# A change to a kernel

A Trainium2 kernel in raw Bass. Each change is traced through the code before it is run; then its result is given, and at the end why.

## The inputs

From the reference program:

~~~python
D_MODEL = 1024
BATCH = 1
SEQ = 2048
DEPTH = 1
CTX_LEN = 256
GRID_W = 64
D_MIX = D_MODEL
HEAD_DIM = 64
D_POOL = D_MIX // 4
D_RWKV = (D_MIX - D_POOL) // 2
D_HGRN = D_MIX - D_POOL - D_RWKV
POOL_WINDOWS = (2, 4, 8, 16)
N_POOL_GROUPS = len(POOL_WINDOWS)
POOL_GROUP = D_POOL // N_POOL_GROUPS
H_RWKV = D_RWKV // HEAD_DIM
H_HGRN = D_HGRN // HEAD_DIM
LORA_W = 64
LORA_A = 64
N_DIR = 2
HGRN_CHUNK = 32
D_RWKV_IN = 3 * D_RWKV + N_DIR * (LORA_W + LORA_A)
D_IN = D_POOL + D_RWKV_IN + 2 * D_HGRN + N_DIR * D_HGRN + D_MIX
ALPHA = float((2 * DEPTH) ** 0.25)
BETA = float((8 * DEPTH) ** -0.25)
LN_EPS = 1e-5
GN_EPS = 64e-5
RMS_EPS = 1e-6
DEPTH_2 = 2
INNER = D_MODEL
A_WIDTH = INNER // 2
B_WIDTH = INNER - A_WIDTH
B_HEADS = B_WIDTH // HEAD_DIM
B_KV_HEADS = B_HEADS // 4
KV_WIDTH = B_KV_HEADS * HEAD_DIM
CONV_WIDTH = 31
Q_BLOCK = 128
ROPE_THETA = 10000.0
C_WIDTH = INNER // 2
C_GROUPS = 4
C_GROUP_DIM = C_WIDTH // C_GROUPS
D_WIDTH = INNER - C_WIDTH
NA_ROWS = 8
def setup_inputs(seed=0):
    out = dict(first_inputs(seed))
    for name, value in second_inputs(seed + 1).items():
        if name != "x":
            out[name + "_2"] = value
    return out
def setup_inputs(seed=0):
    import zlib
    import numpy as np
    out = dict(_drawn_inputs(seed))
    spreads = {}
    factors = {'ctx': 3.826,
     'c_ctx': 3.764,
     'mod_b': 3.835,
     'pool_scale': 4.452,
     'rwkv_w_up': 3.406,
     'rwkv_a0': 8.0,
     'rwkv_gn_g': 7.727,
     'rwkv_gn_b': 8.0,
     'hgrn_norm_g': 7.279,
     'ln_b': 2.872,
     'ctx_2': 4.484,
     'ab_b_ada_2': 8.0,
     'ab_norm_g_2': 8.0,
     'ab_conv_b_2': 8.0,
     'ab_ln_g_2': 8.0,
     'ab_ln_b_2': 8.0,
     'ab_q_norm_g_2': 8.0,
     'ab_k_norm_g_2': 8.0,
     'cd_b_ada_2': 8.0,
     'cd_norm_g_2': 6.981,
     'cd_rpb_2': 8.0}
    for name, (base, spread) in spreads.items():
        noise = np.random.default_rng([zlib.crc32(name.encode()), seed]).standard_normal(out[name].shape)
        drawn = base * np.exp(spread * noise) if base else spread * noise
        out[name] = jnp.asarray(drawn.astype(out[name].dtype))
    for name, factor in factors.items():
        out[name] = (out[name] * factor).astype(out[name].dtype)
    return out
~~~

## The kernel

This version passes the check below. Parts that the changes do not touch are left out, as marked.

~~~python
from contextlib import ExitStack
import numpy as np
import concourse.bass as bass
from concourse import mybir
from concourse.alu_op_type import AluOpType as ALU
F32 = mybir.dt.float32
F32R = mybir.dt.float32r
ACT = mybir.ActivationFunctionType
AX = mybir.AxisListType.X
ds = bass.ds
P = 128
D = 1024
KT = D // P
SEQ = 2048
CTX = 256
T = SEQ + CTX
NT = 512
# ... lines 18 to 26 left out
    def sb(self, name, shape, dt=F32):
        return self.ctx.enter_context(self.nc.sbuf_tensor(f"{self.name}_{name}", list(shape), dt))
    def banks(self, n):
        return [self.ctx.enter_context(self.nc.psum_tensor(f"{self.name}_bank{i}", [P, NT], F32)) for i in range(n)]
    def sem(self, name):
        self.all_sems.append(self.nc.alloc_semaphore(f"{self.name}_{name}"))
        return self.all_sems[-1]
    def sems(self, name, n):
        return [self.sem(f"{name}{i}") for i in range(n)]
class Chain:
    def __init__(self, eng, sem):
        self.eng, self.sem, self.done, self.base, self.n = eng, sem, 0, 0, 0
    def body(self, i, per):
        self.per, self.base, self.n = per, self.done + i * per, 0
    def end(self, count):
        assert self.n == self.per, (self.n, self.per)
        self.done += count * self.per
        self.base, self.n = self.done, 0
# ... lines 45 to 58 left out
        ps = s.banks(2)
        cond_in, act_ready = s.sem("cond_in"), s.sem("act_ready")
        w_full, w_free = s.sems("w_full", 2), s.sems("w_free", 2)
        o_full, o_out = s.sems("o_full", 2), s.sems("o_out", 2)
# ... lines 63 to 108 left out
def split_high(eng, high, x):
    return eng.tensor_copy(high, x)
def split_low(eng, low, x, high):
    return eng.tensor_tensor(low, x, high.bitcast(F32), ALU.subtract)
def split_product(nc, out, lhs, rhs, start, stop):
    nc.tensor.matmul(out, lhs[0], rhs[0], start=start, stop=False)
    nc.tensor.matmul(out, lhs[0], rhs[1], start=False, stop=False)
    return nc.tensor.matmul(out, lhs[1], rhs[0], start=False, stop=stop)
def norm_project(nc, name, x_lat, x_ctx, mod, gain, w, out, groups, ident, eps):
# ... lines 118 to 120 left out
    with ExitStack() as ctx:
        s = Scope(nc, ctx, name)
        hT = [s.sb(f"hT_{part}", [P, KT, T], F32R) for part in ("high", "low")]
        with ExitStack() as ctx1:
# ... lines 125 to 132 left out
            ag = [s1.sb(f"ag{u}", [P, 2]) for u in range(2)]
            va = [s1.sb(f"va{u}", [P, 1]) for u in range(2)]
            sd = [s1.sb(f"sd{u}", [P, 1]) for u in range(2)]
            hf = [s1.sb(f"h{u}", [P, KT, P]) for u in range(2)]
            ps = s1.banks(4)
            split, high_ready, pool_turn = s1.sems("split", 2), s1.sems("high_ready", 2), s1.sem("pool_turn")
            aggr_turn = s1.sem("aggr_turn")
            const_in, fac_ready, chain = s1.sem("const_in"), s1.sem("fac_ready"), s1.sem("chain")
            x_full, xn_full = s1.sems("x_full", 2), s1.sems("xn_full", 2)
            var_ready, sd_ready = s1.sems("var_ready", 2), s1.sems("sd_ready", 2)
            tr_full, lo_free, hi_free = s1.sems("tr_full", 4), s1.sems("lo_free", 2), s1.sems("hi_free", 2)
            NCONST = 5 if gain is None else 6
            with nc.Block() as block:
# ... lines 146 to 175 left out
                def _(act):
                    act.wait_ge(const_in, 16 * NCONST)
                    act.wait_ge(fac_ready, 1)
                    for _, r, t0, rounds, before in SPANS:
                        with act.Fori(0, rounds) as i:
                            for u in range(2):
                                act.wait_ge(var_ready[u], i + before + 1)
                                nc.scalar.activation(sd[u][:], va[u][:], ACT.Sqrt).then_inc(sd_ready[u], 1)
                                act.wait_ge(tr_full[2 * u + 1], i + before + 1)
                                act.wait_ge(split[u], i + before)
                                for j in range(4):
                                    k = 4 + j
                                    e = nc.scalar.activation(hf[u][:, k, :],
                                                             ps[2 * u + 1][:, j * P:(j + 1) * P], ACT.Identity,
                                                             bias=mv[:, r, 0, k:k + 1], scale=fac[:, r, k:k + 1])
                                e.then_inc(hi_free[u], 1)
                @block.gpsimd
                def _(pool):
                    for _, _, t0, rounds, before in SPANS:
                        with pool.Fori(0, rounds) as i:
                            for u in range(2):
# ... lines 197 to 199 left out
                                pool.sem_inc(pool_turn, 1)
                                split_high(nc.gpsimd, hT[0][:, :, to], hf[u][:]).then_inc(high_ready[u], 1)
                                pool.wait_ge(high_ready[u], i + before + 1)
                                split_low(nc.gpsimd, hT[1][:, :, to], hf[u][:], hT[0][:, :, to]).then_inc(split[u], 1)
                @block.vector
                def _(dve):
                    link = Chain(dve, chain)
                    dve.wait_ge(const_in, 16 * NCONST)
                    if gain is None:
                        nc.vector.tensor_scalar(fac[:], mv[:, :, 1, :], 1.0, None, ALU.add).then_inc(fac_ready, 1)
# ... lines 210 to 215 left out
                    for _, r, t0, rounds, before in SPANS:
                        with dve.Fori(0, rounds) as i:
                            link.body(i, 6 if gain is None else 8)
                            for u in range(2):
                                dve.wait_ge(x_full[u], (i + before + 1) * 16)
# ... lines 221 to 223 left out
                                dve.sem_inc(aggr_turn, 1)
                                link(nc.vector.bn_aggr(ag[u][:], st[u][:]))
                                if gain is None:
                                    nc.vector.tensor_scalar(va[u][:], ag[u][:, 1:2], eps, None, ALU.add).then_inc(var_ready[u], 1)
                                else:
                                    link(nc.vector.scalar_tensor_tensor(va[u][:], ag[u][:, 0:1], ag[u][:, 0:1], ag[u][:, 1:2],
                                                                        ALU.mult, ALU.add))
                                    nc.vector.tensor_scalar(va[u][:], va[u][:], eps, None, ALU.add).then_inc(var_ready[u], 1)
                                dve.wait_ge(sd_ready[u], i + before + 1)
# ... lines 233 to 247 left out
        w_sb = [s.sb(f"w{u}", [P, KT, P]) for u in range(2)]
        w_part = [[s.sb(f"w{u}_{part}", [P, KT, P], F32R) for part in ("high", "low")] for u in range(2)]
        high_ready, w_split, w_used, pool_turn = s.sems("w_high_ready", 2), s.sems("w_split", 2), s.sems("w_used", 2), s.sem("pool_turn")
        o = [s.sb(f"o{u}", [P, T]) for u in range(2)]
        ps = s.banks(5)
        w_full, o_out = s.sems("w_full", 2), s.sems("o_out", 2)
        b_full, b_free = s.sems("b_full", 5), s.sems("b_free", 5)
        wv = w.rearrange("(k p) n -> p k n", p=P)
        def chunks(with_ctx):
            return list(enumerate(CHUNKS if with_ctx else CHUNKS[:-1]))
        def spans():
            by_slot, tiles, with_c = [0, 0], 0, 0
# ... lines 260 to 269 left out
        with nc.Block() as block:
            @block.sync
            def _(sp):
                for m0, slots, rounds, _, before, _, _ in spans():
                    with sp.Fori(0, rounds) as i:
                        for u in range(slots):
                            sp.wait_ge(w_split[u], i + before[u])
                            sp.dma_start(w_sb[u][:], wv[:, :, ds((i * slots + u + m0) * P, P)]).then_inc(w_full[u], 16)
            @block.gpsimd
            def _(pool):
                for _, slots, rounds, _, before, _, _ in spans():
                    with pool.Fori(0, rounds) as i:
                        for u in range(slots):
                            pool.wait_ge(w_full[u], (i + before[u] + 1) * 16)
                            pool.wait_ge(w_used[u], i + before[u])
                            pool.sem_inc(pool_turn, 1)
                            split_high(nc.gpsimd, w_part[u][0][:], w_sb[u][:]).then_inc(high_ready[u], 1)
                            pool.wait_ge(high_ready[u], i + before[u] + 1)
                            split_low(nc.gpsimd, w_part[u][1][:], w_sb[u][:], w_part[u][0][:]).then_inc(w_split[u], 1)
            @block.tensor
            def _(pe):
                for _, slots, rounds, with_ctx, before, tb, cb in spans():
                    with pe.Fori(0, rounds) as i:
                        for u in range(slots):
                            pe.wait_ge(w_split[u], i + before[u] + 1)
                            for c, (t0, n) in chunks(with_ctx):
                                pe.wait_ge(b_free[c], i * slots + u + (cb if c == 4 else tb))
                                for k in range(KT):
                                    mm = split_product(nc, ps[c][:, 0:n], [a[:, k, :] for a in w_part[u]], [a[:, k, t0:t0 + n] for a in hT],
                                                       k == 0, k == KT - 1)
                                mm.then_inc(b_full[c], 1)
                            pe.wait_ge(b_full[c], i * slots + u + 1 + (cb if c == 4 else tb))
                            pe.sem_inc(w_used[u], 1)
            def copy_out(eng, copy, i, u, slots, with_ctx, tb, cb, mine):
                for c, (t0, n) in chunks(with_ctx):
                    if c in mine:
                        eng.wait_ge(b_full[c], i * slots + u + 1 + (cb if c == 4 else tb))
                        copy(o[u][:, t0:t0 + n], ps[c][:, 0:n]).then_inc(b_free[c], 1)
            @block.vector
            def _(dve):
                for _, slots, rounds, with_ctx, before, tb, cb in spans():
                    with dve.Fori(0, rounds) as i:
                        for u in range(slots):
                            dve.wait_ge(o_out[u], (i + before[u]) * 16)
                            copy_out(dve, nc.vector.tensor_copy, i, u, slots, with_ctx, tb, cb, (0, 2, 4))
            @block.scalar
            def _(act):
                for m0, slots, rounds, with_ctx, before, tb, cb in spans():
                    with act.Fori(0, rounds) as i:
                        for u in range(slots):
                            act.wait_ge(o_out[u], (i + before[u]) * 16)
                            copy_out(act, nc.scalar.copy, i, u, slots, with_ctx, tb, cb, (1, 3))
                            for c, _ in chunks(with_ctx):
                                act.wait_ge(b_free[c], i * slots + u + 1 + (cb if c == 4 else tb))
                            width = T if with_ctx else SEQ
# ... lines 325 to 342 stand in the diff
        o = [s.sb(f"o{u}", [P, D]) for u in range(2)]
        st = [s.sb(f"st{u}", [P, 2, 6]) for u in range(2)]
        ag = [s.sb(f"ag{u}", [P, 2]) for u in range(2)]
# ... lines 346 to 485 stand in the diff
    WP = W + 2 * POOL_PAD
    with ExitStack() as ctx:
        s = Scope(nc, ctx, "pool")
        u = [s.sb(f"u{t}", [P, ROWS, WP]) for t in range(2)]
        a1, a2, a4, a8 = (s.sb(f"a{k}", [P, ROWS, WP]) for k in (1, 2, 4, 8))
        pooled = [s.sb(f"pooled{t}", [P, ROWS, W]) for t in range(2)]
        cnt = s.sb("cnt", [P, 2, W])
        wd = s.sb("wd", [P, 2, P])
        sc = s.sb("sc", [P, 2])
        o = [s.sb(f"o{t}", [P, SEQ]) for t in range(2)]
        ps = s.banks(4)
        zeroed, const_in, u_in = s.sem("zeroed"), s.sem("const_in"), s.sem("u_in")
        chain, pooled_ready, prod, scaled, stored = (s.sem(n) for n in ("chain", "pooled_ready", "prod", "scaled", "stored"))
        with nc.Block() as block:
            @block.sync
            def _(sp):
# ... lines 502 to 510 left out
                for t in range(2):
                    sp.wait_ge(scaled, 4 * (t + 1))
                    sp.dma_start(yT[t * P:(t + 1) * P, 0:SEQ], o[t][:]).then_inc(stored, 16)
                sp.wait_ge(stored, 32)
            @block.vector
            def _(dve):
                link = Chain(dve, chain)
# ... lines 518 to 521 left out
                for t in range(2):
                    for dst, src, lo, hi, r in ((a1, u[t], 1, WP, (-1, 0)), (a2, a1, 2, WP - 1, (-1, 1)),
                                                (a4, a2, 4, WP - 3, (-2, 2)), (a8, a4, 8, WP - 7, (-4, 4))):
                        if t == 0 and dst in (a4, a8):
                            continue
                        link(nc.vector.tensor_tensor(dst[:, :, lo:hi], src[:, :, lo + r[0]:hi + r[0]],
                                                     src[:, :, lo + r[1]:hi + r[1]], ALU.add))
                    for h, sums in enumerate(((a1, a2), (a4, a8))[t]):
                        q = slice(h * HD, (h + 1) * HD)
# ... lines 531 to 535 left out
            def _(pe):
                for t in range(2):
                    pe.wait_ge(pooled_ready, t + 1)
                    for c in range(4):
                        if t:
                            pe.wait_ge(scaled, c + 1)
                        nc.tensor.matmul(ps[c][:], wd[:, t, :], pooled[t][:, c * 8:(c + 1) * 8, :].rearrange("p r w -> p (r w)"),
                                         start=True, stop=True).then_inc(prod, 1)
            @block.scalar
            def _(act):
                for t in range(2):
                    for c in range(4):
                        act.wait_ge(prod, 4 * t + c + 1)
                        nc.scalar.activation(o[t][:, c * NT:(c + 1) * NT], ps[c][:], ACT.Copy, scale=sc[:, t:t + 1]).then_inc(scaled, 1)
D_R = 384
MT_R = D_R // P
# ... lines 552 to 558 left out
def rwkv_inputs(nc, PT, row0, shift, w0, w_up, a0, a_up, k_k, k_a, r_k, head_ones, seg, R, E, bonusT):
# ... lines 560 to 562 left out
    with ExitStack() as ctx:
# ... lines 564 to 567 left out
        al, be, ka, rh = (s.sb(n, [P, T]) for n in ("al", "be", "ka", "rh"))
# ... lines 569 to 573 left out
        eps_col = s.sb("eps", [P, 1])
        ho, sgm = s.sb("ho", [P, P]), s.sb("sgm", [P, 2, T])
        ps = s.banks(8)
        const_in, raw_in, raw_used = s.sem("const_in"), s.sems("raw_in", 2), s.sems("raw_used", 2)
        chain, achain = s.sem("chain"), s.sem("achain")
# ... lines 579 to 591 left out
        with nc.Block() as block:
            @block.sync
            def _(sp):
                def col(dst, src):
                    sp.dma_start(dst, src, allow_slow_non_contiguous=True).then_inc(const_in, 16)
# ... lines 597 to 616 left out
            def _(pool):
# ... lines 618 to 620 left out
                for m in range(MT_R):
                    for d in range(2):
# ... lines 623 to 628 left out
                        pool.sem_inc(dir_used, 1)
# ... lines 630 to 635 left out
            def _(dve):
# ... lines 637 to 658 left out
                for m in range(MT_R):
# ... lines 660 to 668 left out
                    for d in range(2):
# ... lines 670 to 689 left out
                        wv = w[:, :].rearrange("p (c t) -> p c t", t=P)[:, :, at]
# ... lines 691 to 788 left out
        x_in, x_used = s.sems("x_in", MT_R), s.sems("x_used", MT_R)
# ... lines 790 to 984 left out
        chain, achain = s.sem("chain"), s.sem("achain")
# ... lines 986 to 1223 left out
        chain = s.sem("chain")
# ... lines 1225 to 1374 left out
        ps = s.banks(8)
        const_in, pads, g_in, u_in, gated, sig = (s.sem(n) for n in ("const_in", "pads", "g_in", "u_in", "gated", "sig"))
        dg_ready, tap_prod, tap_out, chain, conv_done = (s.sem(n) for n in ("dg_ready", "tap_prod", "tap_out", "chain", "conv_done"))
# ... lines 1378 to 1546 left out
        const_in, chain = s.sem("const_in"), s.sem("chain")
# ... lines 1548 to 1551 left out
        o_full, o_norm, ot_out = s.sem("o_full"), s.sem("o_norm"), s.sem("ot_out")
# ... lines 1553 to 1571 left out
                def body(kv, h, pair, u):
                    qk.load(sp, h, QK[ds(h * HD, HD), :], QK[ds(kv * HD + NH * HD, HD), :])
                    sp.wait_ge(in_used[u], pair)
                    sp.dma_start(vt[u][:], VT[ds(kv * HD, HD), :]).then_inc(in_full[u], 16)
# ... lines 1576 to 1616 left out
                def body(kv, h, pair, u):
                    pe.wait_ge(in_full[u], (pair + 1) * 16)
                    for g, tiles in enumerate(VG):
                        b, n = grp(h, g)
                        pe.wait_ge(t_free[b], n)
                        pe.sem_inc(turn_, 1)
                        for j, kt in enumerate(tiles):
                            tr = nc.tensor.transpose(tb[b][:, j * HD:(j + 1) * HD], vt[u][:, kt * P:(kt + 1) * P], idn[0:HD, 0:HD])
                        tr.then_inc(t_full[b], 1)
                    pe.wait_ge(qk.ready[u], pair + 1)
                    for c in range(5):
                        score(h, u, 0, c)
                    pe.wait_ge(v_ready, (h + 1) * len(VG))
                    for t in range(QT):
                        step(h, u, t)
                    b, n = grp(h, NGRP - 1)
                    pe.wait_ge(t_free[b], n)
                    last(h, QT - 1, b).then_inc(t_full[b], 1)
# ... lines 1635 to 1673 left out
                def body(kv, h, pair, u):
                    nonlocal y_before
                    y_before = pair * 16
                    link.base, link.n = h * (4 * QT), 0
                    for c in range(5):
                        top(h, 0, c)
                    for t in range(QT):
                        if t:
                            normalise(h, t - 1)
                        for g in groups(t):
                            if t + 1 < QT and (g == 4 or t + 1 < NQL):
                                top(h, t + 1, g)
                            if g in BY_DVE:
                                take(h, t, g, u)
                    normalise(h, QT - 1)
                    b, n = grp(h, NGRP - 1)
                    dve.wait_ge(t_full[b], n + 1)
                    store(h, QT - 1, u, b)
                    dve.sem_inc(t_free[b], 1)
                    assert link.n == 4 * QT, link.n
                    dve.sem_inc(in_used[u], 1)
# ... lines 1695 to 1724 left out
                def body(kv, h, pair, u):
                    for g, tiles in enumerate(VG):
                        b, n = grp(h, g)
                        act.wait_ge(t_full[b], n + 1)
                        nc.scalar.copy(v[:, tiles[0]:tiles[-1] + 1, :].rearrange("p a b -> p (a b)"), tb[b][:, 0:len(tiles) * HD]).then_inc(v_ready, 1)
                        act.wait_ge(v_ready, h * len(VG) + g + 1)
                        act.sem_inc(t_free[b], 1)
                    for t in range(QT):
                        step(h, t)
                    act.wait_ge(ot_out, (h + 1) * QT)
                    act.dma_start(yT[ds(h * HD + row0, HD), :], y[u][:]).then_inc(y_out[u], 16)
# ... lines 1736 to 1754 left out
        ps = s.banks(8)
        const_in, f_in, cw_prod, cw_ready = (s.sem(n) for n in ("const_in", "f_in", "cw_prod", "cw_ready"))
        fin, f_used = s.sems("fin", 2), s.sem("f_used")
        ab_prod, ab_dve, ab_act, chain, folded = (s.sem(n) for n in ("ab_prod", "ab_dve", "ab_act", "chain", "folded"))
# ... lines 1759 to 1845 left out
def neighbours(nc, QKV, rpb, one_hot, ident, yT, row0):
# ... lines 1847 to 1857 left out
    with ExitStack() as ctx:
# ... lines 1859 to 1920 left out
        chain, zeroed = s.sem("chain"), s.sem("zeroed")
# ... lines 1922 to 1925 left out
        o_full, o_norm, ot_out = s.sem("o_full"), s.sem("o_norm"), s.sem("ot_out")
        y_out, turn_ = s.sems("y_out", 2), s.sem("turn")
        def tiles(j):
            lo, rows, _, _ = window(j)
# ... lines 1930 to 1938 left out
        with nc.Block() as block:
            @block.sync
            def _(sp):
                def body(h, pair, u):
                    sp.wait_ge(in_used[u], pair)
                    sp.dma_start(q[u][0:HD, :], QKV[ds(h * HD, HD), 0:SEQ]).then_inc(in_full[u], 16)
                    sp.dma_start(k[u][0:HD, :], QKV[ds(h * HD + NH * HD, HD), :]).then_inc(in_full[u], 16)
                    sp.dma_start(vt[u][:], QKV[ds(h * HD + 2 * NH * HD, HD), :]).then_inc(in_full[u], 16)
                heads(sp, body)
            @block.tensor
            def _(pe):
                def scores(h, u, j):
                    x = j % 2
                    lo, rows, _, _ = window(j)
# ... lines 1953 to 1964 left out
                def step(h, u, j):
# ... lines 1966 to 1985 left out
                    m.then_inc(o_full, 1)
                pe.wait_ge(zeroed, 4)
                def body(h, pair, u):
                    pe.wait_ge(in_full[u], (pair + 1) * 48)
                    for g, tl in enumerate(VG):
                        b, n = grp(h, g)
                        pe.wait_ge(t_free[b], n)
                        pe.sem_inc(turn_, 1)
                        for i, kt in enumerate(tl):
                            tr = nc.tensor.transpose(tb[b][:, i * HD:(i + 1) * HD], vt[u][:, kt * P:(kt + 1) * P], idn[0:HD, 0:HD])
                        tr.then_inc(t_full[b], 1)
                    for j in range(3):
                        scores(h, u, j)
                    pe.wait_ge(v_ready, (h + 1) * len(VG))
                    for j in range(QT):
                        step(h, u, j)
                    b, n = grp(h, NGRP - 1)
                    pe.wait_ge(t_free[b], n)
                    last(h, QT - 2, b, 0)
                    last(h, QT - 1, b, 1).then_inc(t_full[b], 1)
                heads(pe, body)
            @block.vector
            def _(dve):
                link = Chain(dve, chain)
                def weights(h, j):
                    x = j % 2
                    lo, rows, d0, inner = window(j)
# ... lines 2013 to 2029 left out
                def normalise(h, j):
# ... lines 2031 to 2033 left out
                    dve.wait_ge(o_full, h * QT + j + 1)
                    nc.vector.tensor_scalar(o[x][:], ob[:, 0:HD], rs[x][:], None, ALU.mult).then_inc(o_norm, 1)
                def take(h, j):
# ... lines 2037 to 2041 left out
                    dve.sem_inc(t_free[b], 1)
                def body(h, pair, u):
                    link.base, link.n = h * (5 * QT), 0
                    weights(h, 0)
                    weights(h, 1)
                    for j in range(QT):
                        if j + 2 < QT:
                            weights(h, j + 2)
                        if j:
                            normalise(h, j - 1)
                        take(h, j)
                    normalise(h, QT - 1)
                    assert link.n == 5 * QT, link.n
                heads(dve, body)
            @block.scalar
            def _(act):
                def exps(h, j):
                    x = j % 2
                    lo, rows, _, _ = window(j)
# ... lines 2061 to 2066 left out
                def store(h, j, u, b, c):
                    if j == 0:
                        act.wait_ge(y_out[u], y_before)
                    nc.scalar.copy(y[u][:, j * P:(j + 1) * P], tb[b][0:HD, c * P:(c + 1) * P]).then_inc(ot_out, 1)
                    act.wait_ge(ot_out, h * QT + j + 1)
                def take(h, j, u):
# ... lines 2073 to 2087 left out
                    act.sem_inc(t_free[b], 1)
                y_before = 0
                def body(h, pair, u):
                    nonlocal y_before
                    y_before = pair * 16
                    for g, tl in enumerate(VG):
                        b, n = grp(h, g)
                        act.wait_ge(t_full[b], n + 1)
                        nc.scalar.copy(v[:, tl[0]:tl[-1] + 1, :].rearrange("p a b -> p (a b)"), tb[b][:, 0:len(tl) * HD]).then_inc(v_ready, 1)
                        act.wait_ge(v_ready, h * len(VG) + g + 1)
                        act.sem_inc(t_free[b], 1)
                    exps(h, 0)
                    exps(h, 1)
                    for j in range(QT):
                        take(h, j, u)
                        if j + 2 < QT:
                            exps(h, j + 2)
                    b, n = grp(h, NGRP - 1)
                    act.wait_ge(t_full[b], n + 1)
                    store(h, QT - 2, u, b, 0)
                    store(h, QT - 1, u, b, 1)
                    act.sem_inc(t_free[b], 1)
                    act.sem_inc(in_used[u], 1)
                heads(act, body)
            @block.gpsimd
            def _(pool):
# ... lines 2114 to 2116 left out
                def body(h, pair, u):
                    pool.wait_ge(ot_out, (h + 1) * QT)
                    pool.dma_start(yT[ds(h * HD + row0, HD), 0:SEQ], y[u][:]).then_inc(y_out[u], 16)
                heads(pool, body)
                for u in range(2):
                    pool.wait_ge(y_out[u], 16 * NH // 2)
def program(nc, a, out):
    def scratch(name, shape):
        return nc.dram_tensor(name, list(shape), F32).ap()
    mods = [scratch(f"mod{i}", (2, 3 * D)) for i in range(3)]
    pT1, pT2, pT3 = scratch("pT1", (33 * P, T)), scratch("pT2", (22 * P, T)), scratch("pT3", (24 * P, T))
    y1, y2, y3 = (scratch(f"y{i}", (D, T)) for i in range(3))
    R, E = scratch("rwkv_chunks", (CH, MT_R, 2, P, 5, P)), scratch("rwkv_ends", (P, 6, CH))
    bonus, YR, YH = scratch("bonus", (D_R, SEQ)), scratch("y_rwkv", (2, D_R, SEQ)), scratch("y_hgrn", (2, D_R, SEQ))
    x1, x2, c2, qk = scratch("x1", (SEQ, D)), scratch("x2", (SEQ, D)), scratch("c2", (CTX, D)), scratch("qk", (5 * P, T))
    modulation(nc, [(a["c"], a["c_ctx"], a["mod_w"][0], a["mod_b"][0], mods[0]),
                    (a["c_2"], a["c_ctx_2"], a["ab_w_ada_2"][0], a["ab_b_ada_2"][0], mods[1]),
                    (a["c_2"], a["c_ctx_2"], a["cd_w_ada_2"][0], a["cd_b_ada_2"][0], mods[2])])
    norm_project(nc, "p1", a["x"][0], a["ctx"][0], mods[0], None, a["w_in"][0], pT1,
                 [(0, 2, False), (2, 11, True), (13, 3, False), (16, 9, True), (25, 8, False)], a["ident"], 1e-5)
    pool_branch(nc, pT1, a["pool_w"][0], a["pool_scale"][0], a["inv_count"], y1)
    rwkv_inputs(nc, pT1, 2 * P, *[a[n][0] for n in ("rwkv_shift", "rwkv_w0", "rwkv_w_up", "rwkv_a0", "rwkv_a_up", "rwkv_k_k",
                                                    "rwkv_k_a", "rwkv_r_k")], a["head_ones"], a["seg"], R, E, bonus)
    rwkv_scan(nc, R, E, a["masks"], a["levels"], a["ident"], YR)
    hgrn(nc, pT1, 13 * P, 16 * P, 19 * P, a["seg"], a["hgrn_masks"], a["ident"], YH)
    items = []
    for m in range(MT_R):
        r = slice(m * P, (m + 1) * P)
        items.append(dict(w=SEQ, a=YR[0, r, :], b=YR[1, r, :], center=1, eps=64e-5, gain=a["rwkv_gn_g"][0, r],
                          bias=a["rwkv_gn_b"][0, r], plus=bonus[r, :], rotate=0, out=y1[(2 + m) * P:(3 + m) * P, 0:SEQ]))
# ... lines 2147 to 2154 stand in the diff
    for cols, rotate in ((slice(0, SEQ), 1), (slice(SEQ, T), 0)):
        for t in range(5):
            items.append(dict(w=cols.stop - cols.start, a=pT2[(8 + t) * P:(9 + t) * P, cols], b=None, center=0, eps=1e-6,
                              gain=a["ab_q_norm_g_2" if t < 4 else "ab_k_norm_g_2"][0], bias=None, plus=None, rotate=rotate,
                              out=qk[t * P:(t + 1) * P, cols]))
# ... lines 2160 to 2174 stand in the diff
    ones = np.kron(np.eye(2), np.ones((HD, HD))).astype(f)
    c["head_ones"], c["head_mean"] = ones, ones / HD
    c["head_gather"], c["head_spread"] = np.zeros((P, 4, P), f), np.zeros((P, 4, P), f)
    for j in range(4):
        for h in range(2):
            c["head_gather"][h * HD:(h + 1) * HD, j, 32 * j + h] = 1 / HD
            c["head_spread"][32 * j + h, j, h * HD:(h + 1) * HD] = 1
    t = np.arange(HD)
    c["inv_count"] = np.zeros((P, 2, HD), f)
    for g, win in enumerate((2, 4, 8, 16)):
        left = win // 2
        n = np.minimum(t + win - 1 - left, HD - 1) + 1 - np.maximum(t - left, 0)
# ... lines 2187 to 2189 left out
    c["seg"] = np.broadcast_to(m, (P, 2, T)).copy()
# ... lines 2191 to 2201 left out
    c["levels"] = lv.copy()
# ... lines 2203 to 2215 left out
    for r in range(4):
        a = 2 * np.pi * ((m * (4 * np.arange(512)[None] + r)) % SEQ) / SEQ
        for j, v in enumerate((np.cos(a), -np.sin(a))):
# ... lines 2219 to 2226 left out
_INS = ["x", "c", "ctx", "c_ctx", "mod_w", "mod_b", "w_in", "rwkv_shift", "pool_w", "pool_scale", "rwkv_w0", "rwkv_w_up",
        "rwkv_a0", "rwkv_a_up", "rwkv_k_k", "rwkv_k_a", "rwkv_r_k", "rwkv_gn_g", "rwkv_gn_b", "hgrn_norm_g", "w_out", "ln_g",
        "ln_b", "c_2", "ctx_2", "c_ctx_2", "ab_w_ada_2", "ab_b_ada_2", "ab_norm_g_2", "ab_w_in_2", "ab_conv_w_2",
        "ab_conv_b_2", "ab_ln_g_2", "ab_ln_b_2", "ab_q_norm_g_2", "ab_k_norm_g_2", "ab_w_out_2", "cd_w_ada_2", "cd_b_ada_2",
# ... lines 2231 to 2246 left out
~~~

## The check

Each version is built for the chip and then run in the instruction-level simulator with its race detector on. The run must end, and the outputs must be finite and agree with the reference within bounds. A version can fail by a data race, a semaphore race, a deadlock, NaN or inf, wrong values, a read of memory that it has not written, or a refusal by the build. The simulator fills memory that was never written with NaN and refuses most reads of bytes that still belong to an earlier tile.

## Change 1, to the kernel above

~~~diff
--- before.py
+++ after.py
@@ -325,18 +325,19 @@
                             act.dma_start(out[ds((i * slots + u + m0) * P, P), 0:width], o[u][:, 0:width]).then_inc(o_out[u], 16)
                 for u in range(2):
                     act.wait_ge(o_out[u], 16 * ends[u])
-def out_project(nc, name, yT, zT, w, x_in, gate, kind, gain, bias, out, tiles, token0):
+def out_project(nc, name, yT, zT, w, parts, kind, gain, bias):
     a = ALPHA if kind == "ln" else 1.0
+    tiles = [(x_in, n, out, token0 + n * P, g) for g, (x_in, _, out, count, token0) in enumerate(parts) for n in range(count)]
+    N = len(tiles)
     with ExitStack() as ctx:
         s = Scope(nc, ctx, name)
-        w_sb = [s.sb(f"w{u}", [P, D]) for u in range(2)]
+        w_sb = s.sb("w", [P, KT, D])
         w_part = [s.sb(f"w_{part}", [P, KT, D], F32R) for part in ("high", "low")]
         m_part = [[s.sb(f"m{u}_{part}", [P, KT, P], F32R) for part in ("high", "low")] for u in range(2)]
-        w_full, w_high, w_split = s.sems("w_full", 2), s.sem("w_high"), s.sems("w_split", 2)
-        m_high, m_split, pool_turn = s.sems("m_high", 2), s.sems("m_split", 2), s.sem("pool_turn")
-        gate_r, gain_r, bias_r = s.sb("gate", [P, D]), s.sb("gain", [P, D]), s.sb("bias", [P, D])
-        y = [s.sb(f"y{u}", [P, KT, P]) for u in range(2)]
-        z = [s.sb(f"z{u}", [P, KT, P]) for u in range(2)]
+        gate_r = [s.sb(f"gate{g}", [P, D]) for g in range(len(parts))]
+        gain_r, bias_r = s.sb("gain", [P, D]), s.sb("bias", [P, D])
+        y = [s.sb(f"y{u}", [P, KT, P]) for u in range(3)]
+        z = [s.sb(f"z{u}", [P, KT, P]) for u in range(3)]
         m = [s.sb(f"m{u}", [P, KT, P]) for u in range(2)]
         x = [s.sb(f"x{u}", [P, D]) for u in range(2)]
         r = [s.sb(f"r{u}", [P, D]) for u in range(2)]
@@ -346,140 +347,154 @@
         va = [s.sb(f"va{u}", [P, 1]) for u in range(2)]
         sd = [s.sb(f"sd{u}", [P, 1]) for u in range(2)]
         ps = s.banks(4)
-        w_in, chain, aggr_turn = s.sem("w_in"), s.sem("chain"), s.sem("aggr_turn")
-        yz_full, x_full = s.sems("yz_full", 2), s.sems("x_full", 2)
-        silu_ready, mix_ready = s.sems("silu_ready", 2), s.sems("mix_ready", 2)
-        y_full, res_ready = s.sems("y_full", 2), s.sems("res_ready", 2)
-        var_ready, sd_ready = s.sems("var_ready", 2), s.sems("sd_ready", 2)
-        o_full, o_out = s.sems("o_full", 2), s.sems("o_out", 2)
-        rows = [gate] + ([gain] if kind != "plain" else []) + ([bias] if kind == "ln" else [])
-        yv, zv = yT.rearrange("(k p) t -> p k t", p=P), zT.rearrange("(k p) t -> p k t", p=P)
+        w_full, w_high, w_split = s.sems("w_full", KT), s.sem("w_high"), s.sem("w_split")
+        m_high, m_split, pool_turn = s.sem("m_high"), s.sem("m_split"), s.sem("pool_turn")
+        rows_in, chain, aggr_turn = s.sem("rows_in"), s.sem("chain"), s.sem("aggr_turn")
+        yz_full, x_full = s.sems("yz_full", 3), s.sems("x_full", 2)
+        silu_ready, mix_ready = s.sem("silu_ready"), s.sem("mix_ready")
+        y_full, res_ready = s.sem("y_full"), s.sem("res_ready")
+        var_ready, sd_ready = s.sem("var_ready"), s.sem("sd_ready")
+        o_full, o_out = s.sem("o_full"), s.sems("o_out", 2)
+        rows = [(gate, gate_r[g]) for g, (_, gate, _, _, _) in enumerate(parts)]
+        rows += [(gain, gain_r)] * (kind != "plain") + [(bias, bias_r)] * (kind == "ln")
+        yv, zv, wv = (v.rearrange("(k p) t -> p k t", p=P) for v in (yT, zT, w))
         eps = 1e-5 if kind == "ln" else 1e-6
-        rounds = tiles // 2
         with nc.Block() as block:
             @block.sync
             def _(sp):
-                for row, dst in zip(rows, (gate_r, gain_r, bias_r)):
-                    sp.dma_start(dst[:], row.partition_broadcast(P)).then_inc(w_in, 16)
+                def load_yz(t):
+                    cols = slice(tiles[t][3], tiles[t][3] + P)
+                    if t >= 3:
+                        sp.wait_ge(mix_ready, t - 2)
+                    sp.dma_start(z[t % 3][:], zv[:, :, cols]).then_inc(yz_full[t % 3], 16)
+                    sp.dma_start(y[t % 3][:], yv[:, :, cols]).then_inc(yz_full[t % 3], 16)
+                def load_x(t):
+                    if t >= 2:
+                        sp.wait_ge(res_ready, t - 1)
+                    sp.dma_start(x[t % 2][:], tiles[t][0][tiles[t][1] * P:(tiles[t][1] + 1) * P, :]).then_inc(x_full[t % 2], 16)
+                load_yz(0)
                 for k in range(KT):
-                    if k >= 2:
-                        sp.wait_ge(w_split[k % 2], k // 2)
-                    sp.dma_start(w_sb[k % 2][:], w[k * P:(k + 1) * P, :]).then_inc(w_full[k % 2], 16)
-                with sp.Fori(0, rounds) as i:
-                    for u in range(2):
-                        cols = ds((i * 2 + u) * P + token0, P)
-                        sp.wait_ge(mix_ready[u], i)
-                        sp.dma_start(y[u][:], yv[:, :, cols]).then_inc(yz_full[u], 16)
-                        sp.dma_start(z[u][:], zv[:, :, cols]).then_inc(yz_full[u], 16)
-                        sp.wait_ge(res_ready[u], i)
-                        sp.dma_start(x[u][:], x_in[ds((i * 2 + u) * P, P), :]).then_inc(x_full[u], 16)
+                    sp.dma_start(w_sb[:, k, :], wv[:, k, :]).then_inc(w_full[k], 16)
+                    if k == 3:
+                        load_yz(1)
+                for row, dst in rows:
+                    sp.dma_start(dst[:], row.partition_broadcast(P)).then_inc(rows_in, 16)
+                load_x(0)
+                load_yz(2)
+                load_x(1)
+                for t in range(N):
+                    if t + 3 < N:
+                        load_yz(t + 3)
+                    if t + 2 < N:
+                        load_x(t + 2)
             @block.scalar
             def _(act):
-                def silu(i, u):
-                    act.wait_ge(yz_full[u], (i + 1) * 32)
-                    nc.scalar.activation(z[u][:], z[u][:], ACT.Silu).then_inc(silu_ready[u], 1)
-                def tail(i, u):
+                def silu(t):
+                    act.wait_ge(yz_full[t % 3], (t // 3 + 1) * 32)
+                    nc.scalar.activation(z[t % 3][:], z[t % 3][:], ACT.Silu).then_inc(silu_ready, 1)
+                silu(0)
+                for k in range(KT):
+                    act.wait_ge(w_full[k], 16)
+                    nc.scalar.copy(w_part[0][:, k, :], w_sb[:, k, :]).then_inc(w_high, 1)
+                    if k == 3:
+                        silu(1)
+                silu(2)
+                for t in range(N):
+                    if t + 3 < N:
+                        silu(t + 3)
                     if kind != "plain":
-                        act.wait_ge(var_ready[u], i + 1)
-                        nc.scalar.activation(sd[u][:], va[u][:], ACT.Sqrt).then_inc(sd_ready[u], 1)
-                    act.wait_ge(o_full[u], i + 1)
-                    act.dma_start(out[ds((i * 2 + u) * P, P), :], o[u][:]).then_inc(o_out[u], 16)
-                for k in range(KT):
-                    act.wait_ge(w_full[k % 2], (k // 2 + 1) * 16)
-                    nc.scalar.copy(w_part[0][:, k, :], w_sb[k % 2][:]).then_inc(w_high, 1)
-                silu(0, 0)
-                silu(0, 1)
-                if rounds > 1:
-                    with act.Fori(0, rounds - 1) as i:
-                        for u in range(2):
-                            silu(i + 1, u)
-                            tail(i, u)
-                tail(rounds - 1, 0)
-                tail(rounds - 1, 1)
+                        act.wait_ge(var_ready, t + 1)
+                        nc.scalar.activation(sd[t % 2][:], va[t % 2][:], ACT.Sqrt).then_inc(sd_ready, 1)
+                    act.wait_ge(o_full, t + 1)
+                    act.dma_start(tiles[t][2][tiles[t][1] * P:(tiles[t][1] + 1) * P, :], o[t % 2][:]).then_inc(o_out[t % 2], 16)
                 for u in range(2):
-                    act.wait_ge(o_out[u], 16 * rounds)
+                    act.wait_ge(o_out[u], 16 * len(range(u, N, 2)))
             @block.tensor
             def _(pe):
+                def products(u, k):
+                    for h in range(2):
+                        mm = split_product(nc, ps[2 * u + h][:], [a[:, k, :] for a in m_part[u]],
+                                           [a[:, k, h * NT:(h + 1) * NT] for a in w_part], k == 0, k == KT - 1)
+                    return mm
                 for u in range(2):
-                    pe.wait_ge(w_split[u], KT // 2)
-                with pe.Fori(0, rounds) as i:
+                    pe.wait_ge(m_split, u + 1)
+                    for k in range(KT):
+                        if u == 0:
+                            pe.wait_ge(w_split, k + 1)
+                        mm = products(u, k)
+                    mm.then_inc(y_full, 1)
+                with pe.Fori(0, N // 2 - 1) as i:
                     for u in range(2):
-                        pe.wait_ge(m_split[u], i + 1)
-                        pe.wait_ge(res_ready[u], i)
-                        for h in range(2):
-                            for k in range(KT):
-                                mm = split_product(nc, ps[2 * u + h][:], [a[:, k, :] for a in m_part[u]],
-                                                   [a[:, k, h * NT:(h + 1) * NT] for a in w_part], k == 0, k == KT - 1)
-                        mm.then_inc(y_full[u], 1)
+                        pe.wait_ge(m_split, i * 2 + u + 3)
+                        pe.wait_ge(res_ready, i * 2 + u + 1)
+                        for k in range(KT):
+                            mm = products(u, k)
+                        mm.then_inc(y_full, 1)
             @block.gpsimd
             def _(pool):
-                with pool.Fori(0, rounds) as i:
-                    for u in range(2):
-                        pool.wait_ge(mix_ready[u], i + 1)
-                        pool.wait_ge(y_full[u], i)
-                        pool.sem_inc(pool_turn, 1)
-                        split_high(nc.gpsimd, m_part[u][0][:], m[u][:]).then_inc(m_high[u], 1)
-                        pool.wait_ge(m_high[u], i + 1)
-                        split_low(nc.gpsimd, m_part[u][1][:], m[u][:], m_part[u][0][:]).then_inc(m_split[u], 1)
+                for t in range(N):
+                    u = t % 2
+                    pool.wait_ge(mix_ready, t + 1)
+                    if t >= 2:
+                        pool.wait_ge(y_full, t - 1)
+                    pool.sem_inc(pool_turn, 1)
+                    split_high(nc.gpsimd, m_part[u][0][:], m[u][:]).then_inc(m_high, 1)
+                    pool.wait_ge(m_high, t + 1)
+                    split_low(nc.gpsimd, m_part[u][1][:], m[u][:], m_part[u][0][:]).then_inc(m_split, 1)
             @block.vector
             def _(dve):
                 link = Chain(dve, chain)
-                dve.wait_ge(w_in, 16 * len(rows))
-                def mix(i, u):
-                    dve.wait_ge(silu_ready[u], i + 1)
-                    dve.wait_ge(m_split[u], i)
-                    nc.vector.tensor_tensor(m[u][:], y[u][:], z[u][:], ALU.mult).then_inc(mix_ready[u], 1)
-                def finish(i, u):
-                    dve.wait_ge(y_full[u], i + 1)
-                    dve.wait_ge(x_full[u], (i + 1) * 16)
+                def mix(t):
+                    dve.wait_ge(silu_ready, t + 1)
+                    if t >= 2:
+                        dve.wait_ge(m_split, t - 1)
+                    nc.vector.tensor_tensor(m[t % 2][:], y[t % 3][:], z[t % 3][:], ALU.mult).then_inc(mix_ready, 1)
+                def finish(t):
+                    u, gate = t % 2, gate_r[tiles[t][4]]
+                    dve.wait_ge(y_full, t + 1)
+                    dve.wait_ge(x_full[u], (t // 2 + 1) * 16)
                     for h in range(2):
                         c = slice(h * NT, (h + 1) * NT)
-                        g = nc.vector.tensor_tensor(r[u][:, c], ps[2 * u + h][:], gate_r[:, c], ALU.mult)
+                        g = nc.vector.tensor_tensor(r[u][:, c], ps[2 * u + h][:], gate[:, c], ALU.mult)
                     link(g)
-                    dve.wait_ge(o_out[u], i * 16)
+                    if t >= 2:
+                        dve.wait_ge(o_out[u], t // 2 * 16)
                     dst = o if kind == "plain" else r
                     res = nc.vector.scalar_tensor_tensor(dst[u][:], x[u][:], a, r[u][:], ALU.mult, ALU.add)
-                    res.then_inc(res_ready[u], 1)
+                    res.then_inc(res_ready, 1)
+                    dve.wait_ge(res_ready, t + 1)
                     if kind == "plain":
-                        dve.wait_ge(res_ready[u], i + 1)
-                        dve.sem_inc(o_full[u], 1)
+                        dve.sem_inc(o_full, 1)
                         return
-                    dve.wait_ge(res_ready[u], i + 1)
                     for h in range(2):
                         b = nc.vector.bn_stats(st[u][:, h, :], r[u][:, h * NT:(h + 1) * NT])
                     link(b)
                     dve.sem_inc(aggr_turn, 1)
                     link(nc.vector.bn_aggr(ag[u][:], st[u][:]))
-                    if kind == "ln":
-                        link(nc.vector.tensor_copy(va[u][:], ag[u][:, 1:2]))
-                    else:
+                    if kind == "rms":
                         link(nc.vector.scalar_tensor_tensor(va[u][:], ag[u][:, 0:1], ag[u][:, 0:1], ag[u][:, 1:2],
                                                             ALU.mult, ALU.add))
-                    nc.vector.tensor_scalar(va[u][:], va[u][:], eps, None, ALU.add).then_inc(var_ready[u], 1)
-                    dve.wait_ge(sd_ready[u], i + 1)
+                        nc.vector.tensor_scalar(va[u][:], va[u][:], eps, None, ALU.add).then_inc(var_ready, 1)
+                    else:
+                        nc.vector.tensor_scalar(va[u][:], ag[u][:, 1:2], eps, None, ALU.add).then_inc(var_ready, 1)
+                    dve.wait_ge(sd_ready, t + 1)
                     link(nc.vector.reciprocal(sd[u][:], sd[u][:]))
                     if kind == "ln":
                         link(nc.vector.tensor_scalar(r[u][:], r[u][:], ag[u][:, 0:1], sd[u][:], ALU.subtract, ALU.mult))
                         link(nc.vector.tensor_tensor(r[u][:], r[u][:], gain_r[:], ALU.mult))
-                        nc.vector.tensor_tensor(o[u][:], r[u][:], bias_r[:], ALU.add).then_inc(o_full[u], 1)
+                        nc.vector.tensor_tensor(o[u][:], r[u][:], bias_r[:], ALU.add).then_inc(o_full, 1)
                     else:
-                        link(nc.vector.tensor_scalar(r[u][:], r[u][:], sd[u][:], None, ALU.mult))
-                        nc.vector.tensor_tensor(o[u][:], r[u][:], gain_r[:], ALU.mult).then_inc(o_full[u], 1)
-                steps = {"plain": 1, "ln": 7, "rms": 6}[kind]
+                        nc.vector.scalar_tensor_tensor(o[u][:], r[u][:], sd[u][:], gain_r[:], ALU.mult, ALU.mult).then_inc(o_full, 1)
+                mix(0)
                 for k in range(KT):
                     dve.wait_ge(w_high, k + 1)
-                    split_low(nc.vector, w_part[1][:, k, :], w_sb[k % 2][:], w_part[0][:, k, :]).then_inc(w_split[k % 2], 1)
-                mix(0, 0)
-                mix(0, 1)
-                if rounds > 1:
-                    with dve.Fori(0, rounds - 1) as i:
-                        link.body(i, 2 * steps)
-                        for u in range(2):
-                            mix(i + 1, u)
-                            finish(i, u)
-                    link.end(rounds - 1)
-                finish(rounds - 1, 0)
-                finish(rounds - 1, 1)
+                    split_low(nc.vector, w_part[1][:, k, :], w_sb[:, k, :], w_part[0][:, k, :]).then_inc(w_split, 1)
+                mix(1)
+                dve.wait_ge(rows_in, 16 * len(rows))
+                for t in range(N):
+                    if t + 2 < N:
+                        mix(t + 2)
+                    finish(t)
 POOL_CH, POOL_PAD = 256, 8
 def pool_branch(nc, PT, w, scale, inv_count, yT):
     ROWS, W = SEQ // HD, HD
@@ -2147,8 +2162,8 @@
         items.append(dict(w=SEQ, a=YH[0, r, :], b=YH[1, r, :], center=0, eps=1e-6, gain=a["hgrn_norm_g"][0, r],
                           bias=None, plus=None, rotate=0, out=y1[(5 + m) * P:(6 + m) * P, 0:SEQ]))
     head_norm(nc, "hn", items, a["head_mean"], a["head_gather"], a["head_spread"])
-    out_project(nc, "o1", y1, pT1[25 * P:33 * P, :], a["w_out"][0], a["x"][0], mods[0][0, 2 * D:3 * D], "ln", a["ln_g"][0],
-                a["ln_b"][0], x1, SEQ // P, 0)
+    out_project(nc, "o1", y1, pT1[25 * P:33 * P, :], a["w_out"][0], [(a["x"][0], mods[0][0, 2 * D:3 * D], x1, SEQ // P, 0)], "ln",
+                a["ln_g"][0], a["ln_b"][0])
     norm_project(nc, "p2", x1, a["ctx_2"][0], mods[1], a["ab_norm_g_2"][0], a["ab_w_in_2"][0], pT2, [(0, 22, True)], a["ident"], 1e-6)
     conformer(nc, pT2, a["ab_conv_w_2"][0], a["ab_conv_b_2"][0], a["ab_ln_g_2"][0], a["ab_ln_b_2"][0], a["ident"], a["mean_512"], y2)
     items = []
@@ -2160,15 +2175,14 @@
     head_norm(nc, "qk", items, a["head_mean"], a["head_gather"], a["head_spread"], (a["rope_cos"], a["rope_sin"], a["rope_swap"]))
     attention(nc, qk, pT2[13 * P:14 * P, :], a["ident"], y2, 512)
     gates = mods[1]
-    out_project(nc, "o2", y2, pT2[14 * P:22 * P, :], a["ab_w_out_2"][0], x1, gates[0, 2 * D:3 * D], "plain", None, None, x2, SEQ // P, 0)
-    out_project(nc, "o3", y2, pT2[14 * P:22 * P, :], a["ab_w_out_2"][0], a["ctx_2"][0], gates[1, 2 * D:3 * D], "plain", None, None,
-                c2, CTX // P, SEQ)
+    out_project(nc, "o2", y2, pT2[14 * P:22 * P, :], a["ab_w_out_2"][0],
+                [(x1, gates[0, 2 * D:3 * D], x2, SEQ // P, 0), (a["ctx_2"][0], gates[1, 2 * D:3 * D], c2, CTX // P, SEQ)], "plain", None, None)
     norm_project(nc, "p3", x2, c2, mods[2], a["cd_norm_g_2"][0], a["cd_w_in_2"][0], pT3,
                  [(0, 8, False), (8, 8, True), (16, 8, False)], a["ident"], 1e-6)
     fourier(nc, pT3, a["cd_w_fourier_2"][0], a["dft_c"], a["dft_l"], y3)
     neighbours(nc, pT3[4 * P:16 * P, :], a["cd_rpb_2"][0], a["one_hot"], a["ident"], y3, 512)
-    out_project(nc, "o4", y3, pT3[16 * P:24 * P, :], a["cd_w_out_2"][0], x2, mods[2][0, 2 * D:3 * D], "rms", a["final_norm_g_2"], None,
-                out[0], SEQ // P, 0)
+    out_project(nc, "o4", y3, pT3[16 * P:24 * P, :], a["cd_w_out_2"][0], [(x2, mods[2][0, 2 * D:3 * D], out[0], SEQ // P, 0)], "rms",
+                a["final_norm_g_2"], None)
 def constants():
     f = np.float32
     c = {"ident": np.eye(P, dtype=f), "mean_512": np.full((P, P), 1 / 512, f)}
~~~

### Trace

1. Hunks in order.
 - Hunk 1: `out_project` takes `parts`. `w_sb` becomes one [P, KT, D] tensor, `gate_r` one per part, and `y` and `z` have three slots.
 - Hunk 2: most paired semaphores become single counters. `w_full` has KT entries and `yz_full` three. SP, ACT, Pool and DVE are unrolled over N tiles, while PE has a prologue and a `Fori(0, N // 2 - 1)`. `k` becomes the outer loop of the products, and the ln and rms tails are shortened.
 - Hunks 3 and 4: calls o1 and o4 pass one part; o2 and o3 merge into one call with two parts.

2. Shapes and indices.
 - `tiles` gives N = 16 for o1 and o4, and 16 + 2 = 18 for o2.
 - Tile 16 of o2 has x rows 0..127 of `ctx_2`, columns 2048..2175, output c2 rows 0..127 and g = 1. Tile 17 ends at column 2304 = T. The old o3 had `token0` = SEQ and `gates[1]`, so the addresses match.
 - For "plain", `[(gain, gain_r)] * False` is empty, so no DMA takes None. N is even, so the PE loop covers 2 + 2(N/2 - 1) = N tiles.
 - `wv[:, k, :]` holds rows k*128..k*128+127 of w, the same bytes as the old `w[k * P:(k + 1) * P, :]`.

3. Does it fit? KiB per partition for o2: w_sb 32, w_part 64, m_part 16, gates 8, gain and bias 8, y 12, z 12, m, x, r and o 8 each, in all 184 plus under 1 of statistics. The Trainium skill's SBUF page gives about 208 usable. Four PSUM banks are as before. Semaphores fall from 33 to 27.

4. SP loads into y and z.
 - The first three tiles use fresh slots. `load_yz(3)` overwrites slot 0 after `sp.wait_ge(mix_ready, t - 2)` = 1, that is after mix(0), the last reader of y[0] and z[0]. A middle trip, t = 9, waits for 7, so mix(6) on slot 0 is done; the last, t = 17, waits for 15, so mix(14) on slot 2 is done.
 - Could `yz_full[0]` reach 32 from mixed loads? Each tile adds 16 + 16, and tile 3's loads start only after mix(0), which followed silu(0)'s wait for 32. The value 32 therefore means both loads of tile 0. DVE has no wait on y itself, but silu(t) waited for the pair and DVE waits on `silu_ready`.

5. SP loads into x. `load_x(t)` for t >= 2 waits `res_ready` >= t - 1, so res(t-2) has read the slot. DVE waits for (t // 2 + 1) * 16: tiles 0, 2 and 16 need 16, 32 and 144 on slot 0. Only one load per slot is outstanding.

6. Weights. ACT waits `w_full[k]` >= 16, one DMA per semaphore. DVE waits `w_high` >= k + 1 before `split_low`, so the loaded w_sb bytes and the high part both precede it. The removed SP wait on `w_split` guarded reuse of a w_sb slot; w_sb[:, k, :] is now written once. PE in tile 0 waits `pe.wait_ge(w_split, k + 1)` for each k, and tile 1 starts after all eight.

7. Mix and Pool.
 - mix(t) waits `m_split` >= t - 1: for t = 2 that is split_low(0), the last reader of m[0].
 - Pool for t >= 2 waits `y_full` >= t - 1, so matmuls of tile t - 2 have finished reading m_part[u].
 - `split_low` follows the wait `m_high` >= t + 1. Is merging slots into one `m_split` ambiguous? Each Q7 is strict FIFO, and split_high(t+1) completing on all cores before split_low(t+1) is released means split_low(t) is complete. Counts rise in tile order.

8. PE and PSUM.
 - Tile 0 writes banks 0 and 1, tile 1 banks 2 and 3. In the loop, tile t = 2i + u + 2 waits `m_split` >= t + 1 and `res_ready` >= t - 1. For i = 0, u = 0 that is 3 and 1: res(0) came after `link(g)`, so both bank reads are done. The last o2 trip, i = 7, u = 1, waits for 18 and 16.
 - Do interleaved halves disturb accumulation? h = 0 and h = 1 are different banks, and the PSUM page says `first_mm` clears only its own bank, so start at k = 0 in each is sound. `mm` is the h = 1 product at k = 7; matmuls complete in program order, so `y_full` covers both halves.

9. DVE finish.
 - The wait on `o_out[u]` is t // 2 * 16, skipped for t < 2 where it was zero. Tile 2 needs 16, the store of tile 0. The plain path writes o after that wait, and waits for its own `res_ready` before `dve.sem_inc(o_full, 1)`.
 - In ln, the removed copy gave va = ag's variance; now `tensor_scalar` reads `ag[u][:, 1:2]` after the linked `bn_aggr`. `norm_project` has the same form.
 - In rms, `scalar_tensor_tensor(o, r, sd, gain_r, mult, mult)` gives (r*sd)*gain. r was ordered by `res_ready`, and sd by the linked reciprocal; operands all start at partition 0 in SBUF. Can ACT overwrite sd[u] early? Sqrt(t+2) follows ACT's wait `o_full` >= t + 1, which that instruction raised.

10. Does `Chain` still count? Its call body is left out; the visible fields start at base 0 and n 0, and `pool_branch` uses it without `body`, over Python loops. Straight-line use is therefore established. The dropped `steps` fed only `body`. All rows are covered by `dve.wait_ge(rows_in, 16 * len(rows))` before the first finish.

11. Deadlock trial.
 - Start: load_yz(0), silu(0), mix(0), Pool 0. SP issues w 0..3, yz 1, w 4..7, rows, x 0, yz 2, x 1 with no waits. ACT copies and silu(1), silu(2) advance. DVE does its eight splits, mix(1) and mix(2); PE finishes tile 0.
 - Steady trip t: ACT's silu(t+3) needs SP to be past load_x(t+1), which needs res(t-1), and ACT has already passed `o_full` >= t. DVE's mix(t+2) needs silu(t+2), issued one ACT trip earlier, and split_low(t), which needs only mix(t) and tile t - 2's products. finish(t) then needs PE tile t, whose `res_ready` demand is t - 1. No arrow returns to a later action.
 - End: trips with t + 3 >= N skip the y and z loads and silus consistently on SP and ACT, and mix stops at t + 2 >= N. The final waits on `o_out` are 16 * 9 per slot for o2 and 16 * 8 otherwise.

12. Remaining in-place reuse. r[u] rewritten in finish(t+2) follows the last read in finish(t) on the same DVE queue, with finish(t+1)'s linked waits in between. va[u] is rewritten only after `sd_ready` for the earlier tile was waited for. Values are algebraically unchanged.

13. Weighing: no fault was found. The riskiest new access is the three-slot refill of y and z, closed by `sp.wait_ge(mix_ready, t - 2)`; next is the PSUM reuse in the loop, closed by `pe.wait_ge(res_ready, i * 2 + u + 1)`. The forecast is a pass, with residual doubt on the unseen `Chain` call and scope code.

Verdict before the run: it passes the check (chance of passing: 88 in 100).

### Result

The version passed the check. It also gave the right result on a Trainium2 chip.

## Why change 1 passed

A near version failed with a semaphore race:

~~~text
SemaphoreRace: Activation (I-10483) waits for semaphore $100 o1_w_full >= 16, which can be met by SP (I-10394) (incremented it to 16) and also by SP (I-10403) (incremented it to 128): on hardware the wait may pass after either.
~~~

From that version to this one:

~~~diff
--- before.py
+++ after.py
@@ -348,5 +348,5 @@
         sd = [s.sb(f"sd{u}", [P, 1]) for u in range(2)]
         ps = s.banks(4)
-        w_full, w_high, w_split = s.sem("w_full"), s.sem("w_high"), s.sem("w_split")
+        w_full, w_high, w_split = s.sems("w_full", KT), s.sem("w_high"), s.sem("w_split")
         m_high, m_split, pool_turn = s.sem("m_high"), s.sem("m_split"), s.sem("pool_turn")
         rows_in, chain, aggr_turn = s.sem("rows_in"), s.sem("chain"), s.sem("aggr_turn")
@@ -375,5 +375,5 @@
                 load_yz(0)
                 for k in range(KT):
-                    sp.dma_start(w_sb[:, k, :], wv[:, k, :]).then_inc(w_full, 16)
+                    sp.dma_start(w_sb[:, k, :], wv[:, k, :]).then_inc(w_full[k], 16)
                     if k == 3:
                         load_yz(1)
@@ -395,5 +395,5 @@
                 silu(0)
                 for k in range(KT):
-                    act.wait_ge(w_full, (k + 1) * 16)
+                    act.wait_ge(w_full[k], 16)
                     nc.scalar.copy(w_part[0][:, k, :], w_sb[:, k, :]).then_inc(w_high, 1)
                     if k == 3:
~~~

The place that could most easily break is the weight load. Change 1 removes the two-slot `w_sb` and SP's `w_split` wait, so all eight loads of `w_sb[:, k, :]` can be in flight together while ACT consumes them one by one.

The DMA page gives the deciding rule: up to 16 engines finish independently and each adds its own +1, completion is not FIFO per issuing engine, and two in-flight DMAs need separate semaphores when a wait counts only one of them. Here `w_full[k]` receives exactly one DMA, so `act.wait_ge(w_full[k], 16)` can be met only by that load.

The near version put all eight on one `w_full`, totalling 8 × 16 = 128, with waits at `(k + 1) * 16`. The message says the wait for 16 can be met by I-10394 or by I-10403, which brought it to 128. These are likely the k = 0 and k = 7 loads, with I-10483 the first wait. On a chip, other loads' increments could release the copy before row block k has landed; that was not run on a chip.

The old kernel's two-slot reuse was safe because `sp.wait_ge(w_split[k % 2], k // 2)` left one load outstanding per semaphore. `rows_in` and `yz_full` still share, but each is waited for at the total of all loads then issued on it.

The trace in hindsight. The forecast was right. Step 6 decided it: "ACT waits `w_full[k]` >= 16, one DMA per semaphore". It closed the point without giving the out-of-order completion that makes the split necessary, and step 13 ranked the y and z refill as riskier.

Step 3 is false where it says "Semaphores fall from 33 to 27": the new lists give 10 + 3 + 3 + 5 + 2 + 2 + 2 + 3 = 30.

Step 10 rested on the left-out `Chain` call and step 13 kept a doubt on it and on the scope code; the pass and the right result on the chip settle that these work here.

To carry over. When a change drops a slot-reuse wait and lets several DMAs run at once, check that every increment a partial wait does not count is ordered after that wait or after the increments it counts; a shared semaphore is sound only then.
